# A change to a kernel

A Trainium2 kernel in Tile. Each change is traced through the code before it is run; then its result is given, and at the end why.

## The inputs

From the reference program:

~~~python
D_MODEL = 1024
BATCH = 1
SEQ = 256
DEPTH = 1
D_MIX = D_MODEL
D_A = D_MIX // 2
D_B = D_MIX - D_A
N_HEADS_A = 8
HEAD_DIM_A = D_A // N_HEADS_A
N_GROUPS_B = 8
GROUP_DIM_B = D_B // N_GROUPS_B
CHUNK = 128
CONV_WIDTH = 31
D_IN = 2 * D_A + 2 * D_B
D_FF = -(-8 * D_MODEL // (3 * 256)) * 256
N_MOD = 6
EPS = 1e-6
CHUNK_2 = 64
MIX_WIDTH = D_MODEL
POOL_WIDTH = MIX_WIDTH // 2
POOL_WINDOWS = (2, 4, 8, 16)
POOL_GROUP = POOL_WIDTH // len(POOL_WINDOWS)
ATTN_HEADS = 8
HEAD_DIM = (MIX_WIDTH - POOL_WIDTH) // ATTN_HEADS
ATTN_WIDTH = ATTN_HEADS * HEAD_DIM
IDX_HEADS = 8
IDX_DIM = 64
TOPK_MAX = 256
Q_BLOCK = 128
ROPE_THETA = 10000.0
MEM_TOKENS = 256
MEM_HEADS = 4
MEM_HEAD_DIM = 128
MEM_WIDTH = MEM_HEADS * MEM_HEAD_DIM
N_GROUPS = 4
EXPERTS_PER_GROUP = 8
EXPERT_FF = 256
TOP_K_EXPERTS = 2
OFF_POOL = 0
OFF_Q = OFF_POOL + POOL_WIDTH
OFF_K = OFF_Q + ATTN_WIDTH
OFF_V = OFF_K + ATTN_WIDTH
OFF_QI = OFF_V + ATTN_WIDTH
OFF_KI = OFF_QI + IDX_HEADS * IDX_DIM
def setup_inputs(seed=0):
    out = dict(first_inputs(seed))
    for name, value in second_inputs(seed + 1).items():
        if name != "x":
            out[name + "_2"] = value
    return out
def setup_inputs(seed=0):
    import zlib
    import numpy as np
    out = dict(_drawn_inputs(seed))
    spreads = {}
    factors = {'a_ln_g': 3.538,
     'a_ln_b': 6.143,
     'b_conv_b': 2.86,
     'b_gn_b': 3.435,
     'mix_norm_2': 3.475,
     'pool_scale_2': 3.772,
     'q_norm_2': 8.0,
     'k_norm_2': 8.0,
     'idx_k_norm_2': 3.271,
     'xattn_norm_2': 8.0,
     'mem_norm_2': 8.0,
     'xattn_q_norm_2': 8.0,
     'xattn_k_norm_2': 8.0,
     'ffn_norm_2': 3.016,
     'router_group_b_2': 3.31,
     'router_expert_b_2': 6.293}
    for name, (base, spread) in spreads.items():
        noise = np.random.default_rng([zlib.crc32(name.encode()), seed]).standard_normal(out[name].shape)
        drawn = base * np.exp(spread * noise) if base else spread * noise
        out[name] = __import__('jax').numpy.asarray(drawn.astype(out[name].dtype))
    for name, factor in factors.items():
        out[name] = (out[name] * factor).astype(out[name].dtype)
    return out
~~~

## The kernel

This version passes the check below. Parts that the changes do not touch are left out, as marked.

~~~python
import numpy as np
import concourse.bass as bass
import concourse.tile as tile
from concourse import mybir
F32 = mybir.dt.float32
F32R = mybir.dt.float32r
I32 = mybir.dt.int32
U32 = mybir.dt.uint32
AF = mybir.ActivationFunctionType
ALU = mybir.AluOpType
AX = mybir.AxisListType
T, D, DA, DF = 256, 1024, 512, 2816
KT = D // 128
# ... lines 14 to 18 left out
VEC = [
    ("c", 8), ("norm1_g", 8), ("b_u", 4), ("b_val", 4), ("b_gate", 4), ("taps", 4 * TAPS),
    ("conv_b", 4), ("gn_g", 4), ("gn_b", 4), ("on_a", 4), ("on_b", 4), ("norm2_g", 8),
    ("ada_b", 48), ("adaf_b", 16), ("norm_f_g", 8), ("mix_norm", 8), ("pool_scale", 4),
    ("q_norm", 1), ("k_norm", 1), ("ik_norm", 1), ("xn", 8), ("mn", 8), ("xq_norm", 1),
    ("xk_norm", 1), ("fn", 8),
# ... lines 25 to 69 left out
def layout(v):
# ... lines 71 to 84 left out
    vec = {
        "c": cols(g["c"]), "norm1_g": cols(g["norm1_g"]), "b_u": cols(b_in[0:512]),
# ... lines 87 to 94 left out
        "xn": cols(g["xattn_norm_2"]), "mn": cols(g["mem_norm_2"]),
        "xq_norm": cols(g["xattn_q_norm_2"]), "xk_norm": cols(g["xattn_k_norm_2"]),
# ... lines 97 to 110 left out
    for name, arg in PLAN:
# ... lines 112 to 118 left out
        elif name == "in_gv":
# ... lines 120 to 142 left out
        elif name == "mk":
            full(rowk(wkv[:, 0:512]))
        elif name == "mv":
# ... lines 146 to 169 left out
    out = {
        "xt": fm(g["x"][0]), "mt": fm(g["mem_2"][0]), "cv": cv, "cst": constants(), "cosin": rope_tables(),
        "stream": stream,
        "wr": wr.reshape(KT, 128, 40).transpose(1, 0, 2), "br": br,
# ... lines 174 to 176 left out
def plan():
    p = [("mk", 0), ("mv", 0)] + [("ada", i) for i in range(4)]
    p += [("in_gv", 0), ("in_gv", 1), ("misc", 0), ("in_v", 0), ("in_u", 0)]
# ... lines 180 to 195 left out
RAW = ("mk", "mv")
SPLIT = ("in_gv", "in_v", "in_u", "mk", "mv", "out", "fin", "fout", "in2", "in2v", "out2", "wq", "wo")
# ... lines 198 to 202 left out
CONV_PE = (3,)
# ... lines 204 to 215 left out
class View:
# ... lines 217 to 225 left out
    def unsqueeze(self, d):
        return self._step(np.expand_dims(self.arr, d), "unsqueeze", (d,), {})
# ... lines 228 to 231 left out
    def rearrange(self, pattern, **sizes):
        left, right = ([t.split() for t in s.replace("(", " ( ").replace(")", " ) ").split("\n")]
                       for s in pattern.split("->"))
# ... lines 235 to 287 left out
def cost(eng, name, args, kw):
# ... lines 289 to 294 left out
    if eng == "tensor":
        mv = kw["in_"] if name == "transpose" else kw["rhs"]
        n = 128 if name == "transpose" else mv.free()
        fast = any(s[0] == "bitcast" for s in mv.steps)
# ... lines 299 to 301 left out
    if eng == "scalar":
        c = (0.05 if src.buf.pool == "B" else 0.094) + n / 1.2e3
        c += 0.093 * sum(isinstance(kw.get(k), View) for k in ("scale", "bias", "accum_out"))
# ... lines 305 to 317 left out
class Recorder:
    READS = ("in_", "in0", "in1", "lhsT", "rhs", "identity", "scalar", "scalar1", "scalar2",
             "scale", "bias", "in_max", "in_values", "in_to_replace")
# ... lines 321 to 365 left out
    def access(self, op, view, write):
        b = view.buf
# ... lines 368 to 375 left out
        e = view.extent()
        if b.pool == "B":
            e = (0, 128, 0, 512)
        full = write and (b.pool == "B" or view.free() == e[3] - e[2])
# ... lines 380 to 396 left out
    def plan(self, prio):
# ... lines 398 to 402 left out
        since, freed, users, holder, after = {}, {}, {}, {}, []
# ... lines 404 to 435 left out
        while len(order) < n:
# ... lines 437 to 460 left out
            for b in op.new:
                if b not in place:
                    free = slots[b.pool]
                    k = place[b] = min((s, i) for i, s in enumerate(free) if s is not None)[1]
# ... lines 465 to 590 left out
def _build(tc, a, out, dbg, ctx):
# ... lines 592 to 601 left out
    V, S, G, PE, SY = (Engine(rec, e) for e in ("vector", "scalar", "gpsimd", "tensor", "sync"))
    buf = rec.buf
    def view(reg, lo, *dims, dt=F32):
        return rec.part(reg, lo, *dims, dt=dt)
    def Reg():
        return buf("R", CHW)
    def fixed(n, name, dt=F32, constant=True):
        return rec.fixed(const.tile([128, n], dt, name=name), n, constant)
    def small(*dims):
        return buf("s", *dims)
    def show(name, ap):
        if dbg is not None and name in dbg:
            SY.dma_start(out=dbg[name], in_=ap)
# ... lines 615 to 619 left out
    def ahead(name, arg, part=0, parts=1):
        if part == 0:
            loads[name, arg] = Reg()
        n = size(name, arg)
        o, lo, hi = offs[name, arg], n * part // parts, n * (part + 1) // parts
        SY.dma_start(out=loads[name, arg][:, lo:hi],
                     in_=a["stream"][o:o + 128 * n].rearrange("(p n) -> p n", p=128)[:, lo:hi])
    def take(name, arg, parts=1):
        if (name, arg) not in loads:
            for i in range(parts):
                ahead(name, arg, i, parts)
        return loads.pop((name, arg))
    rx = Reg()
    xt = view(rx, 0, KT, T)
    km = view(rx, 2048, 4, T)
    vm = view(rx, 3072, 2, 512)
    mt = view(rx, 2048, KT, T)
    cv, cst = fixed(NV, "cv"), fixed(NC_, "cst")
    SY.dma_start(out=cv, in_=a["cv"])
    SY.dma_start(out=cst[:, 0:132], in_=a["cst"][:, 0:132])
    SY.dma_start(out=xt, in_=a["xt"])
    for pool, n in (("P", 2048), ("P", 2048), ("T", T)):
        rec.host(pool, Reg(), n)
    small_pool = ["T"]
    def col(name, j=0):
        o = VOFF[name] + j
        return cv[:, o:o + 1]
# ... lines 647 to 652 left out
    inv_d = fixed(1, "inv_d")
    G.memset(inv_d, 1.0 / D)
    inv_a = fixed(1, "inv_a")
    G.memset(inv_a, 1.0 / DA)
    inv_h = fixed(1, "inv_h")
    G.memset(inv_h, 1.0 / 128)
# ... lines 659 to 661 left out
    for p in PLAN:
# ... lines 663 to 669 left out
        elif p[0] == "in_gv":
            if p[1]:
                order += [(("in_gv", i), 2 * m + k) for m in range(2) for i in range(2)
# ... lines 673 to 676 left out
    def piece(name):
        p, k = order.pop(next(i for i, (p, _) in enumerate(order) if p[0] == name))
# ... lines 679 to 684 left out
        S.activation(out=b[:, 0], in_=src, func=AF.Copy)
        V.tensor_tensor(out=b[:, 1], in0=src, in1=b[:, 0], op=ALU.subtract)
        return b[:, 0], b[:, 1]
    def bank():
        return buf("B", 512)
# ... lines 690 to 694 left out
    def mm(ps, ls, rs, start, stop):
        for i in range(len(ls)):
            for j in range(len(rs) - i):
                last = i == len(ls) - 1
                PE.matmul(out=ps, lhsT=ls[i], rhs=rs[j], start=start and i + j == 0,
# ... lines 700 to 702 left out
    def dense(name, act_):
        w = piece(name)
        ps = bank()[:, 0:T]
        for k in range(KT):
            mm(ps, at(w, slice(None), slice(128 * k, 128 * k + 128)), at(act_, slice(None), k),
               k == 0, k == KT - 1)
        return ps
    def dense4(name, act_, pieces=range(4), ps=None):
        if not ps:
            two = [bank(), bank()]
            ps = [b[:, T * i:T * i + T] for b in two for i in range(2)]
        for i in pieces:
            w = piece(name)
            for kk in range(2):
                k = 2 * i + kk
                for n in range(4):
                    c = slice(512 * kk + 128 * n, 512 * kk + 128 * n + 128)
                    mm(ps[n], at(w, slice(None), c), at(act_, slice(None), k),
                       k == 0 and n % 2 == 0, k == KT - 1)
        return ps
    def moving(name, act_):
        ps = [bank(), bank()]
        for i in range(4):
            w = piece(name)
            for kk in range(2):
                k = 2 * i + kk
                c = slice(512 * kk, 512 * kk + 512)
                for t in range(2):
                    mm(ps[t], at(act_, slice(None), k, slice(128 * t, 128 * t + 128)),
                       at(w, slice(None), c), k == 0, k == KT - 1)
        return ps
# ... lines 734 to 744 left out
    def pair(reg, kt=KT, lo=0):
        return (view(reg, lo, kt, T, dt=F32R), view(reg, lo + kt * T, kt, T, dt=F32R))
    def split(dst, k, src, scale=None, bias=None):
        ah, al = dst
        if scale is not None:
            S.activation(out=ah[:, k], in_=src, func=AF.Copy, scale=scale)
            V.scalar_tensor_tensor(out=al[:, k], in0=src, scalar=scale, in1=ah[:, k],
                                   op0=ALU.mult, op1=ALU.subtract)
        elif bias is not None:
            S.activation(out=ah[:, k], in_=src, func=AF.Identity, bias=bias)
            V.scalar_tensor_tensor(out=al[:, k], in0=src, scalar=bias, in1=ah[:, k],
                                   op0=ALU.add, op1=ALU.subtract)
        else:
            S.activation(out=ah[:, k], in_=src, func=AF.Copy)
            V.tensor_tensor(out=al[:, k], in0=src, in1=ah[:, k], op=ALU.subtract)
    def small3(n, nm, dt=F32):
        return Recorder.shaped(fixed(2 * n, nm, dt, False), (2, n))
    def ta(nm="ta"):
        return buf(small_pool[0], T)
    def tb(nm="tb"):
        return buf(small_pool[0], T)
    class Sums:
        def __init__(self):
            self.acc, self.n = [], 0
        def add(self, src):
            i = self.n % 2
            self.n += 1
            if self.n <= 2:
                self.acc.append(buf(small_pool[0], T))
            acc = self.acc[i]
            if self.n <= 2:
                S.activation(out=acc, in_=src, func=AF.Square)
                return
            q = buf(small_pool[0], T)
            S.activation(out=q, in_=src, func=AF.Square)
            (G, V)[i].tensor_tensor(out=acc, in0=acc, in1=q, op=ALU.add)
    def rstd(out_, in_):
        S.activation(out=out_, in_=in_, func=AF.Sqrt, bias=eps[0:in_.shape[0], 0:1])
        V.reciprocal(out=out_, in_=out_)
    def square(r):
        r2 = small(2)
        V.tensor_tensor(out=r2, in0=r, in1=r, op=ALU.mult)
        return r2
    def rstd_by(out_, in_, r, r2):
        shape = [128, 2, in_.shape[2]]
        V.tensor_tensor(out=out_, in0=in_, in1=r2[:].unsqueeze(2).to_broadcast(shape), op=ALU.mult)
        rstd(out_, out_)
        V.tensor_tensor(out=out_, in0=out_, in1=r[:].unsqueeze(2).to_broadcast(shape), op=ALU.mult)
    def norm_col(accs, inv):
        ps = bank()
        for t in range(2):
            for i, acc in enumerate(accs):
                PE.matmul(out=ps[:, t:t + 1], lhsT=acc[:, 128 * t:128 * t + 128], rhs=inv,
                          start=(i == 0), stop=(i == len(accs) - 1))
        r = small(2)
        rstd(r, ps[:, 0:2])
        return r
    def norm_bc(r):
        dg = buf(small_pool[0], 2, 128)
        ps = bank()
        for t in range(2):
            V.tensor_scalar(out=dg[:, t], in0=ident, scalar1=r[:, t:t + 1], scalar2=None,
                            op0=ALU.mult)
            PE.matmul(out=ps[:, 128 * t:128 * t + 128], lhsT=ones, rhs=dg[:, t], start=True,
                      stop=True)
        return ps[:, 0:T]
    def head_cols(sqs, by=None):
        n = len(sqs)
        ps = bank()
        p3 = ps[:, 0:4 * n].rearrange("p (t g) -> p t g", t=2)
        for t in range(2):
            for j in range(n):
                PE.matmul(out=p3[:, t, 2 * j:2 * j + 2], lhsT=sqs[j][:, 128 * t:128 * t + 128],
                          rhs=cs("half"), start=True, stop=True)
        r = small(2, 2 * n)
        if by:
            rstd_by(r, p3, *by)
# ... lines 822 to 824 left out
    def head_rows(r):
        ps = bank()
        rt = tb("rt")[0:8]
        for t in range(2):
            PE.transpose(out=ps[0:8, 128 * t:128 * t + 128], in_=r[:, t, 0:8], identity=ident)
        S.activation(out=rt, in_=ps[0:8, 0:T], func=AF.Copy)
        return rt
    def head_bc(rt, j):
        ps = bank()[:, 0:T]
        PE.matmul(out=ps, lhsT=cs("sel", 128 * j, 128 * j + 128, rows=8), rhs=rt, start=True,
                  stop=True)
        return ps
    ca = fixed(KT, "ca")
    S.activation(out=ca, in_=cv[:, VOFF["c"]:VOFF["c"] + 8], func=AF.Silu)
    cond = fixed(64, "cond")
    r1 = Reg()
    caw = view(r1, 3192, KT, 35)
    G.memset(caw, 0.0)
    V.tensor_copy(out=caw[:, :, 3], in_=ca)
    def ada_cols(c, n, step, s, sums):
        p2 = bank()
        for b in range(4):
            PE.matmul(out=p2[:, 4 * b:4 * b + n], lhsT=s[:, 128 * b:128 * b + 128], rhs=sums,
                      start=True, stop=True)
        o = VOFF["ada_b"]
        to, by = (v.rearrange("p (i b) -> p i b", b=4)[:, c:c + step * (n - 1) + 1:step]
                  for v in (cond, cv[:, o:o + 64]))
        V.tensor_tensor(out=to, in0=p2[:, 0:16].rearrange("p (b i) -> p i b", b=4)[:, 0:n],
                        in1=by, op=ALU.add)
    def ada_pe(chunks, then=None):
        s = buf("U", 512)
        ps = bank()
        for i, c in enumerate(chunks):
            w = view(take("ada", c), 0, KT, 512)
            for k in range(KT):
                j = k % 4
                PE.matmul(out=ps[32 * j:32 * j + 32], lhsT=caw[:, k, 3 - i:35 - i], rhs=w[:, k],
                          start=(i == 0 and k < 4), stop=(c == chunks[-1] and k >= 4),
                          tile_position=(0, 32 * j), skip_group_check=True)
            if then:
                then(i)
        S.activation(out=s, in_=ps, func=AF.Copy)
        ada_cols(chunks[0], len(chunks), chunks[-1] - chunks[-2], s, cs("e4", 0, len(chunks)))
    def ada_v(name, i):
        reg = take(name, i)
        w = view(reg, 0, KT, 512)
        s = buf("U", 512)
        for k in range(KT):
            if k == 0:
                V.tensor_scalar(out=s, in0=w[:, 0], scalar1=ca[:, 0:1], scalar2=None, op0=ALU.mult)
            else:
                V.scalar_tensor_tensor(out=s, in0=w[:, k], scalar=ca[:, k:k + 1], in1=s,
                                       op0=ALU.mult, op1=ALU.add)
        ada_cols(i + (12 if name == "adaf" else 0), 1, 1, s, ones[:, 0:1])
    def cd(i, k):
        return cond[:, 8 * i + k:8 * i + k + 1]
    def gain(name, i, tag, k=0, n=KT):
        t, o = fixed(n, tag), VOFF[name] + k
        V.scalar_tensor_tensor(out=t, in0=cond[:, 8 * i + k:8 * i + k + n], scalar=1.0,
                               in1=cv[:, o:o + n], op0=ALU.add, op1=ALU.mult)
        return t
    def modulated(dst, src, g, rbc, i):
        for k in range(KT):
            t = ta()
            V.scalar_tensor_tensor(out=t, in0=src[:, k], scalar=g[:, k:k + 1], in1=rbc,
                                   op0=ALU.mult, op1=ALU.mult)
            split(dst, k, t, bias=cd(i, k))
    def normed(dst, k0, src, n, g, rbc):
        for j in range(n):
            t = ta()
# ... lines 895 to 900 stand in the diff
        V.tensor_tensor(out=d, in0=ident.unsqueeze(1).to_broadcast([128, TAPS, 128]),
# ... lines 902 to 907 stand in the diff
    rb = buf(small_pool[0], T)
# ... lines 909 to 933 stand in the diff
            PE.matmul(out=ps, lhsT=diag[j][:, i], rhs=ypad[:, j, i:i + T], start=(i == 0),
                      stop=(i == TAPS - 1))
        S.activation(out=yc[:, j], in_=ps, func=AF.Identity, bias=col("conv_b", j))
    def conv(js):
        for i in range(TAPS):
            for j in js:
                o = VOFF["taps"] + j * TAPS + i
                w, src = cv[:, o:o + 1], ypad[:, j, i:i + T]
                if j == 0:
                    if i == 0:
                        S.activation(out=yc[:, j], in_=src, func=AF.Identity, scale=w,
                                     bias=col("conv_b", j))
                    else:
                        q = buf(small_pool[0], T)
                        S.activation(out=q, in_=src, func=AF.Copy, scale=w)
                        G.tensor_tensor(out=yc[:, j], in0=yc[:, j], in1=q, op=ALU.add)
                elif i == 0:
                    V.tensor_scalar(out=yc[:, j], in0=src, scalar1=w, scalar2=col("conv_b", j),
                                    op0=ALU.mult, op1=ALU.add)
                else:
                    V.scalar_tensor_tensor(out=yc[:, j], in0=src, scalar=w, in1=yc[:, j],
                                           op0=ALU.mult, op1=ALU.add)
    def glu(ps, j, sg):
        V.scalar_tensor_tensor(out=ypad[:, j, TAPS - 1:], in0=ps, scalar=col("b_val", j), in1=sg,
                               op0=ALU.add, op1=ALU.mult)
    def gate(ps, j):
        t = tb("sg")
        S.activation(out=t, in_=ps, func=AF.Sigmoid, bias=col("b_gate", j))
        return t
    gv = [[], []]
    for m in range(2):
        for i in range(2):
            gv[i] = dense4("in_gv", h, range(2 * m, 2 * m + 2), gv[i])
# ... lines 967 to 970 left out
    SY.dma_start(out=cst[:, 132:], in_=a["cst"][:, 132:])
    r2 = take("misc", 0)
    rows, sp, bsb = view(r2, 0, 3, 512), view(r2, 1536, 8, 128), view(r2, 2560, 4, 128)
    ya = view(r2, 3072, 4, T)
    G.affine_select(out=sp, in_=sp, pattern=[[0, 8], [1, 128]], compare_op=ALU.is_ge, fill=0.0,
                    base=0, channel_multiplier=-1)
    def v_norm(ps):
        for t in range(2):
            V.tensor_tensor(out=vt[:, t], in0=ps[t], in1=rows[:, 0], op=ALU.add)
        for t in range(2):
            S.activation(out=vt[:, t], in_=vt[:, t], func=AF.Gelu)
        mv = small(2, 2)
        for t in range(2):
            s6 = small(6)
            V.bn_stats(out=s6, in_=vt[:, t])
            V.bn_aggr(out=mv[:, t], in_=s6)
        rv = small(2)
        S.activation(out=rv, in_=mv[:, :, 1], func=AF.Sqrt, bias=eps[:, 0:1])
        V.reciprocal(out=rv, in_=rv)
        for t in range(2):
            V.tensor_scalar(out=vt[:, t], in0=vt[:, t], scalar1=mv[:, t, 0:1],
# ... lines 992 to 994 left out
        for t in range(2):
            V.tensor_tensor(out=vt[:, t], in0=vt[:, t], in1=rows[:, 2], op=ALU.add)
    v_norm(moving("in_v", h))
    for j in range(4):
        ps = dense("in_u", h)
        S.activation(out=ya[:, j], in_=ps, func=AF.Gelu, bias=col("b_u", j))
    suma = Sums()
    y = pair(Reg())
    def mix():
        for j in range(4):
            p2 = bank()
            for t in range(2):
                for e in range(2):
                    hh = 2 * j + e
                    PE.matmul(out=p2[64 * e:64 * e + 64, 128 * t:128 * t + 128],
                              lhsT=vt[:, t, 64 * hh:64 * hh + 64], rhs=sp[:, hh], start=True,
                              stop=True, skip_group_check=True)
            mb = ta("mb")
            V.tensor_tensor(out=mb.rearrange("p (t s) -> p t s", t=2),
                            in0=p2[:, 0:T].rearrange("p (t s) -> p t s", t=2),
                            in1=bsb[:, j].unsqueeze(1).to_broadcast([128, 2, 128]), op=ALU.add)
            V.tensor_tensor(out=ya[:, j], in0=mb, in1=ya[:, j], op=ALU.mult)
            suma.add(ya[:, j])
        show("ya", ya)
        bc = norm_bc(norm_col(suma.acc, inv_a))
        normed(y, 0, ya, 4, "on_a", bc)
    mix()
    sumb = Sums()
    def gn():
        sq4 = view(r1, 0, 4, T)
        for j in range(4):
            ps = bank()[:, 0:T]
            PE.matmul(out=ps, lhsT=cs("blk"), rhs=yc[:, j], start=True, stop=True)
            V.tensor_tensor(out=yc[:, j], in0=yc[:, j], in1=ps, op=ALU.subtract)
            S.activation(out=sq4[:, j], in_=yc[:, j], func=AF.Square)
        r = head_cols([sq4[:, j] for j in range(4)])
        rt = head_rows(r)
        for j in range(4):
            bc = head_bc(rt, j)
            V.scalar_tensor_tensor(out=yc[:, j], in0=yc[:, j], scalar=col("gn_g", j), in1=bc,
                                   op0=ALU.mult, op1=ALU.mult)
            S.activation(out=yc[:, j], in_=yc[:, j], func=AF.Silu, bias=col("gn_b", j))
            sumb.add(yc[:, j])
        show("yb", yc)
        normed(y, 4, yc, 4, "on_b", norm_bc(norm_col(sumb.acc, inv_a)))
# ... lines 1040 to 1044 left out
    ada_pe((4, 5))
    def residual(gate):
        sq = Sums()
        def fin(n):
            if gate is None:
                V.tensor_tensor(out=xt[:, n], in0=ac[n], in1=xt[:, n], op=ALU.add)
            else:
                V.scalar_tensor_tensor(out=xt[:, n], in0=ac[n], scalar=cd(gate, n),
                                       in1=xt[:, n], op0=ALU.mult, op1=ALU.add)
            sq.add(xt[:, n])
        return sq, fin
# ... lines 1056 to 1058 left out
    rbc = norm_bc(norm_col(sq2.acc, inv_d))
    rb = buf(small_pool[0], T)
    S.activation(out=rb, in_=rbc, func=AF.Copy)
    ada_pe(range(6, 10))
    g2 = gain("norm2_g", 4, "g2")
    h = pair(Reg())
    modulated(h, xt, g2, rb, 3)
    rhid = Reg()
# ... lines 1067 to 1069 left out
    hids = [(view(rhid, 2048 * i, 2, T, dt=F32R), view(rhid, 2048 * i + 512, 2, T, dt=F32R))
            for i in range(2)]
    def hidden(j, ps):
        for i in range(2):
            sg = tb("sg")
            S.activation(out=sg, in_=ps[i], func=AF.Silu)
            V.tensor_tensor(out=sg, in0=ps[2 + i], in1=sg, op=ALU.mult)
            split(hids[j % 2], i, sg)
    for j in range(NF):
        ps = dense4("fin", h)
# ... lines 1080 to 1086 left out
    gf = gain("norm_f_g", 7, "gf")
    rbf = norm_bc(norm_col(sqf.acc, inv_d))
    rb = buf(small_pool[0], T)
    S.activation(out=rb, in_=rbf, func=AF.Copy)
    sqx = Sums()
    h = pair(Reg())
    for k in range(KT):
        t = ta()
        V.scalar_tensor_tensor(out=t, in0=xt[:, k], scalar=gf[:, k:k + 1], in1=rb, op0=ALU.mult,
                               op1=ALU.mult)
        S.activation(out=xt[:, k], in_=t, func=AF.Identity, bias=cd(6, k))
        split(h, k, xt[:, k], scale=col("mix_norm", k))
        sqx.add(xt[:, k])
    show("xf", xt)
    ri_ = Reg()
    zk, kd, ki = (view(ri_, 256 * i, T) for i in range(3))
    zq, qi = view(ri_, 768, 4, T), view(ri_, 1792, 4, T)
    NK = (128, 256)
    score = [view(ri_, 2816, 128), view(ri_, 2944, 256)]
    cosin = view(ri_, 3200, 2, T)
    SY.dma_start(out=cosin, in_=a["cosin"].rearrange("p (a n) -> p a n", a=2))
    rqk = Reg()
    qn, kn, vt = view(rqk, 0, 4, T), view(rqk, 1024, 4, T), view(rqk, 2048, 2, 512)
    sq4 = view(rqk, 3072, 4, T)
    rb = buf(small_pool[0], T)
    rmx = norm_col(sqx.acc, inv_d)
    rmx = (rmx, square(rmx))
    S.activation(out=rb, in_=norm_bc(rmx[0]), func=AF.Copy)
    def rope(dst, src):
        ps = bank()[:, 0:T]
        PE.matmul(out=ps, lhsT=cs("perm"), rhs=src, start=True, stop=True)
        t = ta("rp")
        G.tensor_tensor(out=dst, in0=src, in1=cosin[:, 0], op=ALU.mult)
        V.tensor_tensor(out=t, in0=ps, in1=cosin[:, 1], op=ALU.mult)
        V.tensor_tensor(out=dst, in0=dst, in1=t, op=ALU.add)
    def unscaled(ps, dst):
        V.tensor_tensor(out=dst, in0=ps, in1=rb, op=ALU.mult)
    wi = small(2, 8)
    def key_index():
        q = tb("sq")
        S.activation(out=q, in_=zk, func=AF.Square)
        pd = bank()[:, 0:T]
        PE.matmul(out=pd, lhsT=cs("dup"), rhs=zk, start=True, stop=True)
        S.activation(out=kd, in_=pd, func=AF.Copy, scale=col("ik_norm"))
        ps = bank()
        for t in range(2):
            PE.matmul(out=ps[:, 8 * t:8 * t + 8], lhsT=zk[:, 128 * t:128 * t + 128],
                      rhs=cs("ident", 64, 72), start=True, stop=True)
        V.scalar_tensor_tensor(out=wi, in0=ps[:, 0:16].rearrange("p (t h) -> p t h", t=2),
                               scalar=(64.0 ** -0.5) * (8.0 ** -0.5),
                               in1=rmx[1][:].unsqueeze(2).to_broadcast([128, 2, 8]), op0=ALU.mult,
                               op1=ALU.mult)
        hc = head_cols([q], rmx)
        V.tensor_tensor(out=kd, in0=kd, in1=norm_bc(hc[:, :, 0]), op=ALU.mult)
        rope(ki, kd)
    def query_index():
# ... lines 1143 to 1146 left out
        for j in range(4):
            for t in range(2):
                two = [bank(), bank()]
                for e in range(2):
                    PE.matmul(out=two[e][:, 0:NK[t]],
                              lhsT=qi[64 * e:64 * e + 64, j, 128 * t:128 * t + 128],
                              rhs=ki[64 * e:64 * e + 64, 0:NK[t]], start=True, stop=True)
                for e in range(2):
                    hh = 2 * j + e
                    rl = ta("rl")[:, 0:NK[t]]
                    S.activation(out=rl, in_=two[e][:, 0:NK[t]], func=AF.Relu)
                    if hh == 0:
                        V.tensor_scalar(out=score[t], in0=rl, scalar1=wi[:, t, 0:1], scalar2=None,
                                        op0=ALU.mult)
                    else:
                        V.scalar_tensor_tensor(out=score[t], in0=rl, scalar=wi[:, t, hh:hh + 1],
                                               in1=score[t], op0=ALU.mult, op1=ALU.add)
        for t in range(2):
            n = NK[t]
            V.memset(score[t][0:64, n - 64:n], LOW)
        show("score", score[1])
        for i in range(8):
            for t in range(2):
                b8 = small(8)
                V.max(out=b8, in_=score[t])
                V.match_replace(out=score[t], in_to_replace=b8, in_values=score[t], imm_value=MARK)
        for t in range(2):
            V.tensor_scalar(out=score[t], in0=score[t], scalar1=MARK, scalar2=NEG,
                            op0=ALU.not_equal, op1=ALU.mult)
    ps = dense4("in2", h)
    S.activation(out=zk, in_=ps[0], func=AF.Copy)
    for j in range(3):
        S.activation(out=zq[:, j], in_=ps[1 + j], func=AF.Copy)
    key_index()
    S.activation(out=zq[:, 3], in_=dense("in2", h), func=AF.Copy)
    query_index()
    def heads(dst, j, ps, g):
        z = tb("z")
        S.activation(out=z, in_=ps, func=AF.Copy, scale=col(g))
        S.activation(out=sq4[:, j], in_=ps, func=AF.Square)
        rope(dst[:, j], z)
    for j in range(4):
# ... lines 1189 to 1196 stand in the diff
        rk = head_cols([sq4[:, j] for j in range(4)], rmx)
        rt = head_rows(rk)
# ... lines 1199 to 1229 stand in the diff
    pw = view(lgb, 2048, 4, 128)
    SY.dma_start(out=pw, in_=a["pw"])
    lg = [view(lga, 0, 8, 128), view(lga, 1024, 8, 256)]
    pt = [view(lga, 3072, 8, 128), view(lgb, 0, 8, 256)]
    def pool(j, ps):
        u = tb("u")
        unscaled(ps, u)
        win = 2 << j
        cur, step = u, 1
        while step < win:
            nx = ta("pl")
            S.activation(out=nx[:, 0:step], in_=cur[:, 0:step], func=AF.Copy)
            V.tensor_tensor(out=nx[:, step:T], in0=cur[:, step:T], in1=cur[:, 0:T - step],
                            op=ALU.add)
            cur, step = nx, 2 * step
        mx = tb("mx")
        V.scalar_tensor_tensor(out=mx[:, 16:T], in0=cur[:, 16:T], scalar=1.0 / win,
                               in1=u[:, 16:T], op0=ALU.mult, op1=ALU.subtract)
        V.tensor_tensor(out=mx[:, 0:16], in0=cur[:, 0:16], in1=cs("rec", 16 * j, 16 * j + 16),
                        op=ALU.mult)
        V.tensor_tensor(out=mx[:, 0:16], in0=mx[:, 0:16], in1=u[:, 0:16], op=ALU.subtract)
        p2 = bank()[:, 0:T]
        PE.matmul(out=p2, lhsT=pw[:, j], rhs=mx, start=True, stop=True)
        yp = ta("yp")
        S.activation(out=yp, in_=p2, func=AF.Copy, scale=col("pool_scale", j))
        split(y, j, yp)
    def attend():
        for j in range(4):
            for t in range(2):
                n = NK[t]
                two = [bank(), bank()]
                for e in range(2):
                    PE.matmul(out=two[e][:, 0:n],
                              lhsT=qn[64 * e:64 * e + 64, j, 128 * t:128 * t + 128],
                              rhs=kn[64 * e:64 * e + 64, j, 0:n], start=True, stop=True)
                for e in range(2):
                    hh = 2 * j + e
                    V.scalar_tensor_tensor(out=lg[t][:, hh], in0=two[e][:, 0:n],
                                           scalar=rq[:, t, hh:hh + 1], in1=score[t],
                                           op0=ALU.mult, op1=ALU.add)
        sums = []
        for t in range(2):
            mxn = small(8)
            V.reduce_max(out=mxn, in_=lg[t], axis=AX.X)
            V.tensor_scalar(out=mxn, in0=mxn, scalar1=-1.0, scalar2=None, op0=ALU.mult)
            sume = small(8)
            sums.append(sume)
# ... lines 1277 to 1279 left out
        return sums
    def attended(sums):
        for t in range(2):
            V.reciprocal(out=sums[t], in_=sums[t])
            for i in range(0, 8, 4):
                V.tensor_tensor(out=lg[t][:, i:i + 4], in0=lg[t][:, i:i + 4],
                                in1=sums[t][:, i:i + 4].unsqueeze(2).to_broadcast(
                                    [128, 4, NK[t]]), op=ALU.mult)
            for hh in range(8):
                ps = bank()
                for s in range(t + 1):
                    PE.transpose(out=ps[:, 128 * s:128 * s + 128],
                                 in_=lg[t][:, hh, 128 * s:128 * s + 128], identity=ident)
                (S.copy if hh % 2 else V.tensor_copy)(out=pt[t][:, hh], in_=ps[:, 0:NK[t]])
        for j in range(4):
            ps = bank()[:, 0:T]
            for t in range(2):
                for s in range(t + 1):
                    for e in range(2):
                        hh = 2 * j + e
                        PE.matmul(out=ps[64 * e:64 * e + 64, 128 * t:128 * t + 128],
                                  lhsT=vt[:, s, 64 * hh:64 * hh + 64],
                                  rhs=pt[t][:, hh, 128 * s:128 * s + 128],
                                  start=(s == 0), stop=(s == t), skip_group_check=True)
            split(y, 4 + j, ps)
    key_norm()
    sums = attend()
    for j in range(4):
        pool(j, dense("in2", h))
    ps = moving("in2v", h)
    for t in range(2):
        S.activation(out=vt[:, t], in_=ps[t], func=AF.Copy, scale=rmx[0][:, t:t + 1])
    rd1 = Reg()
    wr, br = view(rd1, 3072, KT, 40), view(rd1, 3072 + KT * 40, 40)
    SY.dma_start(out=wr, in_=a["wr"])
    SY.dma_start(out=br, in_=a["br"])
# ... lines 1316 to 1322 stand in the diff
    accum("out2", ac, y, range(4), first=True)
    accum("out2", ac, y, range(4, 8), last=True, fin=fin)
    show("x3", xt)
    rh, rc2 = Reg(), Reg()
    h = pair(rh)
    om = buf("P", 2, 4, T, dt=F32R)
    om = (om[:, 0], om[:, 1])
    rec.host("W", rc2[:, 2048:4096], T)
    small_pool[0] = "W"
    qm, pm = view(rd1, 0, 4, T), view(rd1, 1024, 4, 2, T)
    lm = [view(rc2, 1024 * t, 4, T) for t in range(2)]
    for k in range(KT):
        split(h, k, xt[:, k], scale=col("xn", k))
    rx_ = norm_col(sq4_.acc, inv_d)
    ps = dense4("wq", h)
    pr = bank()
    for j in range(4):
        S.activation(out=qm[:, j], in_=ps[j], func=AF.Copy, scale=col("xq_norm"))
        q = tb("sq")
        S.activation(out=q, in_=ps[j], func=AF.Square)
        for t in range(2):
            PE.matmul(out=pr[:, 4 * t + j:4 * t + j + 1], lhsT=q[:, 128 * t:128 * t + 128],
                      rhs=inv_h, start=True, stop=True)
    rmq = small(2, 4)
    rstd_by(rmq, pr[:, 0:8].rearrange("p (t j) -> p t j", t=2), rx_, square(rx_))
    V.tensor_scalar(out=rmq, in0=rmq, scalar1=128.0 ** -0.5, scalar2=None, op0=ALU.mult)
    units = [(i, t) for i in range(2) for t in range(2)]
    sume = small(2, 4)
    for i, t in units:
        ps = bank()
        for jj in range(2):
            j = 2 * i + jj
            PE.matmul(out=ps[:, T * jj:T * jj + T], lhsT=qm[:, j, 128 * t:128 * t + 128],
                      rhs=km[:, j], start=True, stop=True)
        mxn = small(2)
        V.reduce_max(out=mxn, in_=ps.rearrange("p (j m) -> p j m", j=2), axis=AX.X)
        V.scalar_tensor_tensor(out=mxn, in0=mxn, scalar=-1.0, in1=rmq[:, t, 2 * i:2 * i + 2],
                               op0=ALU.mult, op1=ALU.mult)
        for jj in range(2):
            j = 2 * i + jj
            S.activation(out=lm[t][:, j], in_=ps[:, T * jj:T * jj + T], func=AF.Exp,
                         bias=mxn[:, jj:jj + 1], scale=rmq[:, t, j:j + 1],
                         accum_out=sume[:, t, j:j + 1])
    for i, t in units:
        V.reciprocal(out=sume[:, t, 2 * i:2 * i + 2], in_=sume[:, t, 2 * i:2 * i + 2])
        V.tensor_tensor(out=lm[t][:, 2 * i:2 * i + 2], in0=lm[t][:, 2 * i:2 * i + 2],
                        in1=sume[:, t, 2 * i:2 * i + 2].unsqueeze(2).to_broadcast([128, 2, T]),
                        op=ALU.mult)
        for jj in range(2):
            j = 2 * i + jj
            ps = bank()
            for s in range(2):
                PE.transpose(out=ps[:, 128 * s:128 * s + 128],
# ... lines 1376 to 1379 left out
        if t == 1:
            for j in (2 * i, 2 * i + 1):
                ps = bank()[:, 0:T]
                for s in range(2):
                    PE.matmul(out=ps, lhsT=vm[:, s, 128 * j:128 * j + 128], rhs=pm[:, j, s],
                              start=(s == 0), stop=(s == 1))
                split(om, j, ps)
# ... lines 1387 to 1390 left out
    ht = view(rx, 2048, 2, D)
    rf = norm_col(sq5.acc, inv_d)
    pl = bank()
    lgt = small3(40, "lgt")
    for t in range(2):
        for k in range(KT):
            PE.matmul(out=pl[:, 64 * t:64 * t + 40], lhsT=xt[:, k, 128 * t:128 * t + 128],
                      rhs=wr[:, k], start=(k == 0), stop=(k == KT - 1))
    for t in range(2):
        V.scalar_tensor_tensor(out=lgt[:, t], in0=pl[:, 64 * t:64 * t + 40],
                               scalar=rf[:, t:t + 1], in1=br, op0=ALU.mult, op1=ALU.add)
    for t in range(2):
        for i in range(2):
            ps = bank()
            for kk in range(4):
                PE.transpose(out=ps[:, 128 * kk:128 * kk + 128],
                             in_=xt[:, 4 * i + kk, 128 * t:128 * t + 128], identity=ident)
            S.activation(out=ht[:, t, 512 * i:512 * i + 512], in_=ps, func=AF.Copy,
                         scale=rf[:, t:t + 1])
# ... lines 1410 to 1418 left out
    def iota(n):
        return cs("iota", 0, n).unsqueeze(1).to_broadcast([128, 2, n])
    for t in range(2):
        V.max(out=m8[:, t], in_=lgt[:, t, 0:8])
    for t in range(2):
        V.max_index(out=i8[:, t], in_max=m8[:, t], in_values=lgt[:, t, 0:8])
    V.tensor_copy(out=gi[:, :, 0:1], in_=i8[:, :, 0:1])
    V.tensor_tensor(out=g4, in0=iota(4), in1=over(gi[:, :, 0:1], 4), op=ALU.is_equal)
    V.tensor_tensor(out=eg, in0=lgt[:, :, 8:40].rearrange("p t (g e) -> p t g e", g=4),
                    in1=g4[:].unsqueeze(3).to_broadcast([128, 2, 4, 8]), op=ALU.mult)
    V.tensor_reduce(out=ei, in_=eg.rearrange("p t g e -> p t e g"), axis=AX.X, op=ALU.add)
    for t in range(2):
        V.max(out=e8[:, t], in_=ei[:, t])
    for t in range(2):
        V.max_index(out=j8[:, t], in_max=e8[:, t], in_values=ei[:, t])
    V.tensor_copy(out=gi[:, :, 1:3], in_=j8[:, :, 0:2])
    V.scalar_tensor_tensor(out=gi[:, :, 1:3], in0=over(gi[:, :, 0:1], 2), scalar=8.0,
                           in1=gi[:, :, 1:3], op0=ALU.mult, op1=ALU.add)
    V.tensor_tensor(out=am, in0=iota(32), in1=over(gi[:, :, 1:2], 32), op=ALU.is_equal)
    V.tensor_tensor(out=a2, in0=iota(32), in1=over(gi[:, :, 2:3], 32), op=ALU.is_equal)
    V.tensor_tensor(out=asum, in0=am, in1=a2, op=ALU.add)
    pp, pc = bank(), bank()
    PE.matmul(out=pp[:, 0:32], lhsT=cs("triu"), rhs=asum[:, 0], start=True, stop=True)
    PE.matmul(out=pp[:, 32:64], lhsT=ones, rhs=asum[:, 0], start=True, stop=False)
    PE.matmul(out=pp[:, 32:64], lhsT=cs("triu"), rhs=asum[:, 1], start=False, stop=True)
    V.tensor_scalar(out=far, in0=asum, scalar1=-4096.0, scalar2=4096.0, op0=ALU.mult, op1=ALU.add)
    V.tensor_tensor(out=pos, in0=far, in1=pp[:, 0:64].rearrange("p (t e) -> p t e", t=2),
                    op=ALU.add)
    slot_ = fixed(32, "slot", constant=False)
    V.tensor_copy(out=slot_, in_=cs("iota"))
    def places(q):
        s8 = buf("U", 2, 8, CAP)
        for t in range(2):
            V.tensor_tensor(out=s8[:, t], in0=slot_[:].unsqueeze(1).to_broadcast([128, 8, CAP]),
                            in1=pos[:, t, 4 * q:4 * q + 8].unsqueeze(2).to_broadcast(
# ... lines 1454 to 1456 left out
    V.tensor_scalar(out=ng[:, :, 0:1], in0=m8[:, :, 0:1], scalar1=-1.0, scalar2=None, op0=ALU.mult)
    V.tensor_tensor(out=ng[:, :, 2:3], in0=e8[:, :, 1:2], in1=e8[:, :, 0:1], op=ALU.subtract)
    for t in range(2):
        S.activation(out=ex[:, t], in_=lgt[:, t, 0:4], func=AF.Exp, bias=ng[:, t, 0:1],
                     accum_out=ng[:, t, 1:2])
    S.activation(out=ng[:, :, 2:3], in_=ng[:, :, 2:3], func=AF.Exp)
    V.tensor_scalar(out=ng[:, :, 3:4], in0=ng[:, :, 2:3], scalar1=1.0, scalar2=None, op0=ALU.add)
    V.tensor_tensor(out=ng[:, :, 3:4], in0=ng[:, :, 3:4], in1=ng[:, :, 1:2], op=ALU.mult)
    V.reciprocal(out=pw_[:, :, 0:1], in_=ng[:, :, 3:4])
    V.tensor_tensor(out=pw_[:, :, 1:2], in0=pw_[:, :, 0:1], in1=ng[:, :, 2:3], op=ALU.mult)
    V.tensor_tensor(out=wt, in0=am, in1=over(pw_[:, :, 0:1], 32), op=ALU.mult)
    V.tensor_tensor(out=a2, in0=a2, in1=over(pw_[:, :, 1:2], 32), op=ALU.mult)
    V.tensor_tensor(out=wt, in0=wt, in1=a2, op=ALU.add)
    PE.matmul(out=pc[:, 0:32], lhsT=ones, rhs=asum[:, 0], start=True, stop=False)
    PE.matmul(out=pc[:, 0:32], lhsT=ones, rhs=asum[:, 1], start=False, stop=True)
    mc = small(1)
    V.reduce_max(out=mc, in_=pc[:, 0:32], axis=AX.X)
    rd = small(8)
    rs_ = small(1)
    V.tensor_scalar(out=rd, in0=cs("thr"), scalar1=mc[:, 0:1], scalar2=None, op0=ALU.is_lt)
    V.tensor_reduce(out=rs_, in_=rd, axis=AX.X, op=ALU.add)
    nr = fixed(1, "nr", I32, False)
    V.tensor_copy(out=nr, in_=rs_)
    show("wt", wt)
    show("pos", pos)
    def gather(xg, s8):
        for k in range(KT):
            ps = bank()[:, 0:T]
            for t in range(2):
                PE.matmul(out=ps, lhsT=ht[:, t, 128 * k:128 * k + 128],
                          rhs=s8[:, t].rearrange("p e c -> p (e c)"), start=(t == 0),
                          stop=(t == 1))
            if k % 2:
                S.activation(out=xg[:, k], in_=ps, func=AF.Copy, scale=col("fn", k))
            else:
                V.tensor_scalar(out=xg[:, k], in0=ps, scalar1=col("fn", k), scalar2=None,
                                op0=ALU.mult)
    def combine(q, ye, sw, ac, ns=range(8)):
        for n in ns:
            PE.matmul(out=ac[n], lhsT=ye[:, 128 * n:128 * n + 128], rhs=sw,
                      start=(q == 0 and n % 2 == 0), stop=(q == 7), skip_group_check=True)
    def experts(reg_, ac, s8):
        last = None
        xg, ye = view(reg_, 0, KT, T), view(reg_, 2048, D)
        hid, sw, hT = (view(reg_, 3072 + T * i, T) for i in range(3))
        for q in range(8):
            if q % 2 == 0:
# ... lines 1504 to 1507 left out
                for t in range(2):
                    V.tensor_tensor(out=w8[:, t], in0=s8[:, t],
                                    in1=wt[:, t, 4 * q:4 * q + 8].unsqueeze(2).to_broadcast(
                                        [128, 8, CAP]), op=ALU.mult)
                s8 = None
            pg = bank()
            for s in range(4):
                reg = take("gu", (q, s))
                w = view(reg, 0, 4, 2, 512)
                for kk in range(2):
                    k = 2 * s + kk
                    for e in range(4):
                        o_ = 128 * (q % 2) + 32 * e
                        PE.matmul(out=pg[32 * e:32 * e + 32], lhsT=xg[:, k, o_:o_ + 32],
                                  rhs=w[:, e, kk], start=(k == 0), stop=(k == KT - 1),
# ... lines 1523 to 1527 left out
            ps = bank()
            for t in range(2):
                PE.transpose(out=ps[:, 128 * t:128 * t + 128],
# ... lines 1531 to 1533 left out
            ps = bank()
            for f in range(2):
                PE.transpose(out=ps[:, 128 * f:128 * f + 128], in_=hid[:, 128 * f:128 * f + 128],
                             identity=ident)
            V.tensor_copy(out=hT, in_=ps[:, 0:256])
            pd = [bank(), bank()]
            if q == 7:
                break
            for f in range(2):
                reg = take("dn", (q, f))
                w = view(reg, 0, 4, D)
                for i in range(2):
                    for e in range(4):
                        PE.matmul(out=pd[i][32 * e:32 * e + 32],
# ... lines 1548 to 1554 left out
        for i in range(2):
            w = view(regs[i], 0, 2, 2, 4, T)
            for m in range(2):
                for f in range(2):
                    for e in range(4):
                        PE.matmul(out=pd[i][32 * e:32 * e + 32, T * m:T * m + T],
# ... lines 1561 to 1567 left out
                V.tensor_tensor(out=xt[:, n:n + 2], in0=ac.b[n // 2], in1=xt[:, n:n + 2],
                                op=ALU.add)
                SY.dma_start(out=out[:, n:n + 2], in_=xt[:, n:n + 2])
# ... lines 1571 to 1575 left out
    with tc.For_i(1, rounds, 1):
        V.tensor_scalar(out=slot_, in0=slot_, scalar1=float(CAP), scalar2=None, op0=ALU.add)
        experts(Reg(), Accum(), None)
        rec.flush()
def kernel(**inputs):
# ... lines 1581 to 1588 left out
    out = nc.dram_tensor("out_0_dram", (128, KT, T), F32, kind="ExternalOutput").ap()
# ... lines 1590 to 1594 left out
~~~

## The check

Each version is built for the chip and then run in the instruction-level simulator with its race detector on. The run must end, and the outputs must be finite and agree with the reference within bounds. A version can fail by a data race, a semaphore race, a deadlock, NaN or inf, wrong values, a read of memory that it has not written, or a refusal by the build. The simulator fills memory that was never written with NaN and refuses most reads of bytes that still belong to an earlier tile. Tile gives a tile its slot at its first write; tiles of one tag take their slots in the order in which the code first writes them, while other ready work may be reordered; a deadlock over slots is found when the kernel is built. The race detector takes semaphore waits and drains, with what follows from them, as order. Queue order serves between TensorE's matmuls and transposes, except in the row-tile case below; on another engine it does not order a compute instruction's write after an earlier compute instruction's read, whatever the distance. It also counts as data races, when nothing orders them, two engines on one PSUM bank and 32-partition quadrant, reads included; two matmuls from different row tiles of one tiling mode into one bank and quadrant; and two Pool instructions in which different Q7 cores both read or both write the same 16 partitions, the cores being counted from each operand's start partition. A wait on an engine's compute instruction covers its earlier compute instructions. Most reads of SBUF or PSUM bytes last written under another tensor's name are refused, padding included.

## Change 1, to the kernel above

~~~diff
--- before.py
+++ after.py
@@ -895,6 +895,31 @@
             V.scalar_tensor_tensor(out=t, in0=src[:, j], scalar=col(g, j), in1=rbc, op0=ALU.mult,
                                    op1=ALU.mult)
             split(dst, k0 + j, t)
+    def memory():
+        hm = (view(Reg(), 0, KT, T),)
+        for k in range(KT):
+            S.activation(out=hm[0][:, k], in_=mt[:, k], func=AF.Copy, scale=col("mn", k))
+        sums = Sums()
+        for k in range(KT):
+            sums.add(mt[:, k])
+        rmem = norm_col(sums.acc, inv_d)
+        rmem2 = square(rmem)
+        def k_norm_mem(j, ps):
+            q = tb("sq")
+            S.activation(out=q, in_=ps, func=AF.Square)
+            S.activation(out=km[:, j], in_=ps, func=AF.Copy, scale=col("xk_norm"))
+            p2 = bank()
+            for t in range(2):
+                PE.matmul(out=p2[:, t:t + 1], lhsT=q[:, 128 * t:128 * t + 128], rhs=inv_h, start=True,
+                          stop=True)
+            rk = small(2, 1)
+            rstd_by(rk, p2[:, 0:2].unsqueeze(2), rmem, rmem2)
+            V.tensor_tensor(out=km[:, j], in0=km[:, j], in1=norm_bc(rk[:, :, 0]), op=ALU.mult)
+        for j, ps in enumerate(dense4("mk", hm)):
+            k_norm_mem(j, ps)
+        ps = moving("mv", hm)
+        for t in range(2):
+            S.activation(out=vm[:, t], in_=ps[t], func=AF.Copy, scale=rmem[:, t:t + 1])
     def diagonal(j):
         d = Reg()[:, 0:128 * TAPS].rearrange("p (i n) -> p i n", i=TAPS)
         o = VOFF["taps"] + j * TAPS
@@ -902,6 +927,9 @@
                         in1=cv[:, o:o + TAPS].unsqueeze(2).to_broadcast([128, TAPS, 128]),
                         op=ALU.mult)
         return d
+    SY.dma_start(out=mt, in_=a["mt"])
+    ahead("mk", 0)
+    ahead("mv", 0)
     sums = Sums()
     for k in range(KT):
         sums.add(xt[:, k])
@@ -909,25 +937,31 @@
     S.activation(out=rb, in_=norm_bc(norm_col(sums.acc, inv_d)), func=AF.Copy)
     rxr = Reg()
     xr = view(rxr, 0, KT, T)
-    diag = {j: diagonal(j) for j in CONV_PE}
     for k in range(KT):
         V.tensor_tensor(out=xr[:, k], in0=xt[:, k], in1=rb, op=ALU.mult)
     h = pair(Reg())
-    for i in range(2):
-        ada_pe((i, i + 2))
-        if i == 0:
-            ahead("in_gv", 0)
-            ahead("in_gv", 1)
-        g1 = gain("norm1_g", 1, f"g1_{i}", 4 * i, 4)
-        for k in range(4 * i, 4 * i + 4):
-            t = ta()
-            V.tensor_scalar(out=t, in0=xr[:, k], scalar1=g1[:, k - 4 * i:k - 4 * i + 1],
-                            scalar2=cd(0, k), op0=ALU.mult, op1=ALU.add)
-            split(h, k, t)
+    memory()
+    ada_pe((0, 2))
+    g1 = gain("norm1_g", 1, "g1_0", 0, 4)
+    for k in range(0, 4):
+        t = ta()
+        V.tensor_scalar(out=t, in0=xr[:, k], scalar1=g1[:, k - 0:k - 0 + 1],
+                        scalar2=cd(0, k), op0=ALU.mult, op1=ALU.add)
+        split(h, k, t)
+    ahead("in_gv", 0)
+    ada_pe((1, 3))
+    g1 = gain("norm1_g", 1, "g1_1", 4, 4)
+    for k in range(4, 8):
+        t = ta()
+        V.tensor_scalar(out=t, in0=xr[:, k], scalar1=g1[:, k - 4:k - 4 + 1],
+                        scalar2=cd(0, k), op0=ALU.mult, op1=ALU.add)
+        split(h, k, t)
+    ahead("in_gv", 1)
     ypad = view(r1, 0, 4, TAPS - 1 + T)
     yc = view(r1, 1144, 4, T)
     vt = view(r1, 2168, 2, 512)
     G.memset(ypad[:, :, 0:TAPS - 1], 0.0)
+    diag = {j: diagonal(j) for j in CONV_PE}
     def conv_pe(j):
         ps = bank()[:, 0:T]
         for i in range(TAPS):
@@ -1189,8 +1223,6 @@
         heads(qn, j, dense("in2", h), "q_norm")
     rq = head_cols([sq4[:, j] for j in range(4)], rmx)
     V.tensor_scalar(out=rq, in0=rq, scalar1=64.0 ** -0.5, scalar2=None, op0=ALU.mult)
-    SY.dma_start(out=mt, in_=a["mt"])
-    ahead("mk", 0)
     for j in range(4):
         heads(kn, j, dense("in2", h), "k_norm")
     def key_norm():
@@ -1199,31 +1231,6 @@
         for j in range(4):
             V.tensor_tensor(out=kn[:, j], in0=kn[:, j], in1=head_bc(rt, j), op=ALU.mult)
         show("kn", kn)
-    def memory():
-        hm = (view(Reg(), 0, KT, T),)
-        for k in range(KT):
-            S.activation(out=hm[0][:, k], in_=mt[:, k], func=AF.Copy, scale=col("mn", k))
-        sums = Sums()
-        for k in range(KT):
-            sums.add(mt[:, k])
-        rmem = norm_col(sums.acc, inv_d)
-        rmem2 = square(rmem)
-        def k_norm_mem(j, ps):
-            q = tb("sq")
-            S.activation(out=q, in_=ps, func=AF.Square)
-            S.activation(out=km[:, j], in_=ps, func=AF.Copy, scale=col("xk_norm"))
-            p2 = bank()
-            for t in range(2):
-                PE.matmul(out=p2[:, t:t + 1], lhsT=q[:, 128 * t:128 * t + 128], rhs=inv_h, start=True,
-                          stop=True)
-            rk = small(2, 1)
-            rstd_by(rk, p2[:, 0:2].unsqueeze(2), rmem, rmem2)
-            V.tensor_tensor(out=km[:, j], in0=km[:, j], in1=norm_bc(rk[:, :, 0]), op=ALU.mult)
-        for j, ps in enumerate(dense4("mk", hm)):
-            k_norm_mem(j, ps)
-        ps = moving("mv", hm)
-        for t in range(2):
-            S.activation(out=vm[:, t], in_=ps[t], func=AF.Copy, scale=rmem[:, t:t + 1])
     ry = Reg()
     y = pair(ry)
     lga, lgb = Reg(), Reg()
@@ -1316,7 +1323,6 @@
     for k in range(KT):
         V.tensor_scalar(out=wr[:, k], in0=wr[:, k], scalar1=col("fn", k), scalar2=None,
                         op0=ALU.mult)
-    memory()
     attended(sums)
     ac = Accum()
     sq4_, fin = residual(None)
~~~

### Trace

1. The hunks in order.
 - Hunk 1 defines `memory()` earlier, before `diagonal`. Its body is unchanged: one `Reg()` for `hm`, T-pool buffers, small `s` buffers, banks, and writes to `km` and `vm`.
 - Hunk 2 moves the `mt` DMA and `ahead("mk", 0)` up, and adds `ahead("mv", 0)`. This touches rx columns 2048..4096 and two R slots.
 - Hunk 3 calls `memory()` after `h = pair(Reg())`, unrolls the two `ada_pe` trips, separates the two `in_gv` prefetches, and moves `diag` after the `ypad` memset.
 - Hunk 4 drops the late `mt` DMA and `mk` prefetch.
 - Hunk 5 removes the old definition.
 - Hunk 6 removes the late `memory()` call before `attended(sums)`.

2. Names at the first call. Does `memory()` reach anything not yet defined? It uses `Sums`, `norm_col`, `square`, `rstd_by`, `norm_bc`, `dense4`, `moving`, `tb`, `small` and `bank`, all defined above `diagonal`. `inv_d` and `inv_h` are filled by `G.memset(inv_d, 1.0 / D)` and `G.memset(inv_h, 1.0 / 128)` near the top. `eps` is also used by the norm of `xt` just before, through `rstd`. No name is late.

3. Constants. Only `cst[:, 0:132]` is loaded at the start; the rest arrives after the gv matmuls with `SY.dma_start(out=cst[:, 132:], ...)`. Does `memory()` read a column at or above 132? Its matmuls take `inv_d`, `inv_h`, and, in `norm_bc`, `ones`; `ident` is read there by the `tensor_scalar` that fills `dg`. It calls neither `head_cols` (which reads `cs("half")`) nor `head_bc` (which reads `cs("sel")`). `norm_bc` already runs earlier for `rb`, in `S.activation(out=rb, in_=norm_bc(norm_col(sums.acc, inv_d)), ...)`, so `ident` and `ones` are needed there too. The columns "mn" and "xk_norm" belong to `cv`, which `SY.dma_start(out=cv, in_=a["cv"])` loads whole at the start.

4. The rx overlay. `xt` is columns 0..2048, `mt` 2048..4096, `km` 2048..3072, `vm` 3072..4096. Is `mt` overwritten while still wanted?
 - `km[:, 0]` lies on `mt[:, 0]`, `km[:, 3]` on `mt[:, 3]`, and `vm[:, 1]` covers 3584..4096, that is `mt[:, 6]` and `mt[:, 7]`.
 - The readers of `mt` are the eight Copy activations into `hm` and the eight Square activations of `Sums`.
 - `km[:, 0]` reads `ps` from the `mk` matmuls, whose accumulation stops at k = 7 and so needs all eight `hm` copies. That data chain does not cover the Squares.
 - The `km` product does depend on `rmem`, but the first Copy into `km` does not. Its order after the Squares is a write after read on identical bytes of one buffer, which is tracked from the accesses. All of these are ScalarE instructions in program order; a same-engine write after read still needs more than queue order in the detector, and that comes from the waits that Tile adds for accesses to the same bytes of rx.
 The move leaves this relation untouched.

5. Lifetime of `km` and `vm`. They must now survive from the start to the `units` loop. What writes rx 2048..4096 between? The printed later view is `ht = view(rx, 2048, 2, D)`, filled after the memory attention. `residual` writes `xt[:, n]`, columns below 2048. `rxr`, `rhid`, `ri_`, `rqk`, `lga`, `lgb` and `rd1` are separate `Reg()`s. In the left-out lines (1056-1058, 1067-1069, 1080-1086) no writer can be read, and none is assumed.

6. R slots. Does the early section ask for more than before?
 - Counted there from creation: rx, three hosts, r1, which is 5.
 - In the old code, during the second `ada_pe`: rxr, diag, h, two `in_gv`, one ada register, giving 11.
 - In the new code, in `memory()`: rxr, `mk`, `mv`, `hm`, plus `h` if counted at creation, giving 10. `h` is first written only after the first `ada_pe`, so 9 without it.
 - In the second `ada_pe`: rxr, h, `in_gv` 0 and one ada register, with `mk`, `mv`, `hm` finished, giving 9.
 - With `in_gv` 1 and then diag: 5 + h + 2 + 1 = 9, or 10 with rxr still held.
 The code-order demand falls. Late, around rqk, ri_, lga, lgb, ry and rd1, the three registers of `memory()` disappear as well.

7. Could prefetches create a cycle? Ada loads have no data input. First writes in code order are `mk`, `mv`, `rxr`, `hm`, ada 0, ada 2, `h`, `in_gv` 0, and so on. Each earlier one frees without needing a later one: `hm` and `mk` feed only `km`, `mv` feeds only `vm`, and ada 0 needs only `caw`. In particular `in_gv` 0 comes after `h`, so it cannot starve it. The choice lines of `plan` (437-460) are left out; by the stated first-write order no cycle appears.

8. T pool. A host of 4096 columns gives 16 buffers of 256. Held in `memory()`: `rb` until `xr` is done, two accumulators, one or two Square temporaries, then `sq` and the `dg` of `norm_bc`. That is well under 16. `small_pool[0]` is still "T", as it was at the old call.

9. PSUM. `dense4` takes two banks, each with one start at n even, k = 0; the odd n half finds cleared bits and overwrites, as the Trainium skill's PSUM page describes for two groups sharing a bank on disjoint columns. While the four outputs are consumed, `p2` and the `norm_bc` bank add two. `moving` then takes two more. Nothing else is open: `gv` starts later and `Accum` much later. Eight banks suffice.

10. Piece order. `piece` pops the first entry whose name matches, so taking "mk" and "mv" before "in_gv" is order free. `plan()` already begins with `("mk", 0), ("mv", 0)`. `ahead` fills `loads["mk", 0]` and `loads["mv", 0]`, popped by `take`. The old code had `mv` loaded on demand by `take`; a prefetch writes the same register.

11. The unrolled loop. Trip 0: chunks (0, 2) write `cond` 0..3 and 8..11; `g1` reads `cond` 8..11 and `cd(0, k)` reads 0..3. Trip 1: chunks (1, 3) write 4..7 and 12..15; `g1` reads 12..15, and the index `k - 4` runs 0..3. Tags `g1_0` and `g1_1` match the old names. All eight `h` slices get written.

12. Moved `diag`. It reads `ident` and `cv`, and fills all 31 * 128 = 3968 columns. `conv_pe` is only defined after it, so `diag[3]` exists at any call.

13. Engines. `hm` is fp32 in SBUF written by ScalarE; the GpSimd add in `Sums` touches only SBUF buffers, the accumulator and the Square temporary, at all 128 partitions, each core on its own 16. `rstd_by` has one PSUM input, `p2`. These operands are legal.

14. Weighing. No fault was traced. The riskiest new access is the early write of `km` and `vm` into rx, kept for most of the kernel; `ht = view(rx, 2048, 2, D)` is the next printed reuse and follows the last read. The remaining doubt is slot choice in the unseen planner lines. The forecast is a pass.

Verdict before the run: it passes the check (chance of passing: 82 in 100).

### Result

The version passed the check.

## Why change 1 passed

A near version read memory that it had not written, or went out of bounds:

~~~text
RuntimeError: Attempt to read data for sbuf tensor R1_0_132 (id: 62) accessed memory that's uninitialized
~~~

From that version to this one:

~~~diff
--- before.py
+++ after.py
@@ -928,4 +928,7 @@
                         op=ALU.mult)
         return d
+    SY.dma_start(out=mt, in_=a["mt"])
+    ahead("mk", 0)
+    ahead("mv", 0)
     sums = Sums()
     for k in range(KT):
@@ -938,4 +941,5 @@
         V.tensor_tensor(out=xr[:, k], in0=xt[:, k], in1=rb, op=ALU.mult)
     h = pair(Reg())
+    memory()
     ada_pe((0, 2))
     g1 = gain("norm1_g", 1, "g1_0", 0, 4)
~~~

The change deletes both the late `memory()` before `attended(sums)` and the late loads of `mt` and `mk`. Later code still reads `rhs=km[:, j]` in the `units` loop and `lhsT=vm[:, s, ...]` after it, and the only printed writers of `km` and `vm` are inside `memory()`. The new call after `h = pair(Reg())` is what keeps those reads valid. It fills all four `km` slices and both `vm` slices, over rx columns 2048..4096. `SY.dma_start(out=mt, in_=a["mt"])` stands before it and supplies its input.

The near version differs exactly by these lines: no `mt` load, no `ahead` pair, no call. Its run stopped on uninitialized memory in `R1_0_132`. The message does not name the reading instruction; the first printed read left without a writer is the `km` matmul, so that read is likely.

Early placement holds because `hm` and the `Sums` Squares read `mt` before `km` and `vm` reuse its bytes, and the next printed view there, `ht`, is filled after the memory attention. The deciding rule comes from the check and its message: bytes must be written before they are read.

On a chip. No chip run of this version is shown, and a pass in the simulator leaves that open.

The trace in hindsight. Step 7 is false in at least two reasons. `hm` does not feed only `km`: `moving("mv", hm)` makes it feed `vm` too. And `rxr` does not free without a later register: `xr[:, 4]` to `xr[:, 7]` are read with the second `g1`, which needs ada 1 and ada 3, first written after `in_gv` 0. Neither slip made a deadlock, as the build and the pass show. Steps 4 and 5 carry the pass: the writes of `km` and `vm` over `mt`, then their survival until `ht`. Recounted: `vm[:, 1]` is 3584..4096, on `mt[:, 6]` and `mt[:, 7]`; step 6's totals of 11, 10 and 9 stand only with all three hosts counted from creation. The trace never says that the moved call is now the sole writer of both views, which is the risk that the near run shows; step 14 names the access but closes it only by the later reuse. Step 4's tracking, step 5's left-out spans, step 7's planner and step 8's 16 buffers, through `CHW`, rest on left-out lines. The pass settles those doubts for the simulator.

To carry over. When a change moves a helper that is the only writer of long-lived views, check that exactly one call remains before their first read, that its input load precedes it, and that nothing reuses those bytes in between.
